# A change to a kernel

A Trainium2 kernel in Tile. Each change is traced through the code before it is run; then its result is given, and at the end why.

## The inputs

From the reference program:

~~~python
D_MODEL = 1024
BATCH = 1
SEQ = 256
DEPTH = 1
CHUNK = 64
EPS = 1e-6
RWKV_HEAD = 64
RWKV_HEADS = 8
RWKV_WIDTH = RWKV_HEADS * RWKV_HEAD
DECAY_LORA = 64
ICLR_LORA = 64
GATE_LORA = 128
GN_EPS = 64e-5
MLSTM_HEADS = 4
MLSTM_DK = 64
MLSTM_DV = 128
MLSTM_QK = MLSTM_HEADS * MLSTM_DK
MLSTM_WIDTH = MLSTM_HEADS * MLSTM_DV
CONV_WIDTH = 4
GATE_SOFTCAP = 15.0
MIX_WIDTH = RWKV_WIDTH + MLSTM_WIDTH
RWKV_COLS = 3 * RWKV_WIDTH + DECAY_LORA + ICLR_LORA + GATE_LORA
MLSTM_COLS = 2 * MLSTM_QK + 2 * MLSTM_WIDTH + 2 * MLSTM_HEADS
IN_COLS = RWKV_COLS + MLSTM_COLS
N_GROUPS = 4
EXPERTS_PER_GROUP = 8
N_EXPERTS = N_GROUPS * EXPERTS_PER_GROUP
TOP_K = 2
D_EXPERT = 256
DEPTH_2 = 2
N_EVEN = (DEPTH_2 + 1) // 2
N_ODD = DEPTH_2 // 2
GLA_HEADS = 4
GLA_DK = 64
GLA_DV = 128
GLA_RANK = 16
GLA_TAU = 16.0
GLA_CHUNK = 64
GLA_QK = GLA_HEADS * GLA_DK
GLA_V = GLA_HEADS * GLA_DV
SWA_HEADS = 8
SWA_KV_HEADS = 2
SWA_HEAD_DIM = 64
SWA_GROUP = SWA_HEADS // SWA_KV_HEADS
WINDOW = 128
def setup_inputs(seed=0):
    out = dict(first_inputs(seed))
    for name, value in second_inputs(seed + 1).items():
        if name != "x":
            out[name + "_2"] = value
    return out
def setup_inputs(seed=0):
    import zlib
    import numpy as np
    out = dict(_drawn_inputs(seed))
    spreads = {}
    factors = {'ada_b': 4.535,
     'mix_norm_w': 8.0,
     'rwkv_w_up': 25.304,
     'rwkv_k_k': 200.0,
     'rwkv_k_a': 4.478,
     'rwkv_gn_w': 64.0,
     'rwkv_gn_b': 200.0,
     'mlstm_conv_b': 200.0,
     'mlstm_i_b': 64.0,
     'mlstm_hn_w': 64.0,
     'ffn_norm_w': 34.528,
     'moe_b_group': 64.0,
     'moe_b_router': 64.0,
     'final_norm_w': 2.718,
     'gla_b_gate_2': 8.0,
     'gla_norm_w_2': 23.933,
     'attn_sinks_2': 200.0,
     'rwkv_w0': 8.0,
     'mlstm_conv_w': 8.0,
     'mlstm_f_b': 8.0,
     'ada_b_2': 2.956,
     'rel_bias_2': 20.594,
     'pool_scale_2': 5.947}
    for name, (base, spread) in spreads.items():
        noise = np.random.default_rng([zlib.crc32(name.encode()), seed]).standard_normal(out[name].shape)
        drawn = base * np.exp(spread * noise) if base else spread * noise
        out[name] = __import__('jax').numpy.asarray(drawn.astype(out[name].dtype))
    for name, factor in factors.items():
        out[name] = (out[name] * factor).astype(out[name].dtype)
    return out
~~~

## The kernel

This version passes the check below. Parts that the changes do not touch are left out, as marked.

~~~python
from contextlib import ExitStack
import numpy as np
import concourse.bass as bass
import concourse.tile as tile
from concourse import mybir
from concourse._compat import with_exitstack
F32 = mybir.dt.float32
F32R = mybir.dt.float32r
BF16 = mybir.dt.bfloat16
U32 = mybir.dt.uint32
I32 = mybir.dt.int32
AF = mybir.ActivationFunctionType
ALU = mybir.AluOpType
AX = mybir.AxisListType
PSUM = bass.MemoryType.PSUM
T = 256
D = 1024
EPS = 1e-6
GN_EPS = 64e-5
DECAY = float(np.exp(-0.5))
NEG = -1e30
LEVELS = (16, 32)
NWSLOT = 8
NSPLIT = 3
# ... lines 25 to 30 stand in the diff
    ("rwkv_k_a", 4), ("rwkv_r_k", 4), ("rwkv_gn_w", 4), ("rwkv_gn_b", 4), ("mlstm_conv_w", 16),
    ("mlstm_conv_b", 4), ("mlstm_hn_w", 4),
    ("norm_w_2", 32), ("gla_b_gate_2", 2), ("gla_norm_w_2", 1), ("pool_scale_2", 8),
]
VEC_OFF = {}
_o = 0
for _n, _r in VEC_ROWS:
    VEC_OFF[_n] = _o
    _o += _r
assert _o <= 128
def shape_constants():
    parts = []
    off = {}
    def put(name, a):
        a = np.asarray(a, np.float32)
        full = np.zeros((128, a.shape[1]), np.float32)
        full[: a.shape[0]] = a
        off[name] = (sum(p.shape[1] for p in parts), a.shape[1])
        parts.append(full)
    i = np.arange(128)
    j64 = np.arange(64)
    put("ident", np.eye(128))
    same = (i[:, None] // 64 == i[None, :] // 64).astype(np.float32)
    put("hsel", (i[:, None] // 64 == np.arange(2)[None, :]).astype(np.float32))
    put("late", np.zeros((128, 0)))
    put("bd", same)
    put("bdc", np.eye(128) - same / 64.0)
    s = (i % 64)[:, None]
    t = j64[None, :]
    strict = (t > s).astype(np.float32)
    incl = (t >= s).astype(np.float32)
    put("mask_si", np.concatenate([strict, incl], 1))
    put("eye64", (t == s).astype(np.float32))
    low = np.arange(16)[None, :] > np.arange(16)[:, None]
    put("neg_low16", np.broadcast_to(-low.astype(np.float32).reshape(1, 256), (128, 256)))
    for l in LEVELS:
        put(f"lev{l}", ((s // (2 * l) == t // (2 * l)) & (s // l < t // l)).astype(np.float32))
    rst = np.ones((128, T), np.float32)
    rst[:, ::64] = 0.0
    put("reset64", rst)
    put("negmask", np.where(i[:, None] <= np.arange(T)[None, :], 0.0, NEG))
    put("triu", (i[:, None] <= i[None, :]).astype(np.float32))
    put("striu", (i[:, None] < i[None, :]).astype(np.float32))
    put("iota32", np.broadcast_to(np.arange(32), (128, 32)))
    put("slots", np.broadcast_to(np.where(np.arange(32) < CAP, np.arange(32), -7), (128, 32)))
    put("gla_mask", incl)
    dist = np.arange(128)
    big = 16 + (np.log(np.maximum(dist, 1) / 16.0) / np.log(8.0) * 16).astype(np.int32)
    bucket = np.where(dist < 16, dist, np.minimum(big, 31))
    put("buckets", (np.arange(32)[:, None] == bucket[None, :]).astype(np.float32))
    put("ident_rev", np.eye(128)[::-1])
    put("pool", np.zeros((128, 0)))
    for w in (2, 4, 8, 16):
        t = np.arange(BAND)[None, :]
        d = t - i[:, None]
        win = ((d >= 0) & (d < w)).astype(np.float32)
        put(f"band{w}", win / np.float32(w) - (d == 0))
        t = t[:, :16]
        put(f"head{w}", win[:, :16] / np.minimum(t + 1, w).astype(np.float32) - (d[:, :16] == 0))
    return np.concatenate(parts, 1), off
CONST, COFF = shape_constants()
NEARLY, NCONST = COFF["late"][0], COFF["pool"][0]
class Net:
    def __init__(self, ctx, tc, I, const, out, dbg=None):
        self.tc, self.nc, self.I, self.out = tc, tc.nc, I, out
        self.dbg = dbg or {}
        self.cpool = ctx.enter_context(tc.tile_pool(name="const", bufs=1))
        self.wpool = ctx.enter_context(tc.tile_pool(name="wslots", bufs=NWSLOT))
        self.spool = ctx.enter_context(tc.tile_pool(name="wsplit", bufs=NSPLIT))
        self.tpool = ctx.enter_context(tc.tile_pool(name="work", bufs=NT4))
        self.mpool = ctx.enter_context(tc.tile_pool(name="misc", bufs=2))
        self.psum = ctx.enter_context(tc.tile_pool(name="psum", bufs=1, space=PSUM))
        self.dpool = ctx.enter_context(tc.tile_pool(name="scratch", bufs=1, space=bass.MemoryType.DRAM))
        self.const_ap = const
        self.lanes, self.done = [[], []], set()
# ... lines 106 to 116 left out
    def step(self, lane):
        name, gen = self.lanes[lane][0]
        if next(gen, None) is None:
            self.done.add(name)
            self.lanes[lane].pop(0)
# ... lines 122 to 124 left out
    def arrival(self):
        n = len(self.freed) - NWSLOT
        return max(self.loaded, self.freed[n] if n >= 0 else 0.0) + LOAD
    def fill(self, gap):
        end = self.now + gap
        while self.now < end:
# ... lines 131 to 137 left out
            else:
                break
        self.now = max(self.now, end)
    def need(self, *names):
        for n in names:
            lane = next((i for i in range(2) if any(m == n for m, _ in self.lanes[i])), None)
            while n not in self.done:
                self.step(lane)
    def hi(self, n=400):
        return self.tc.high_priority(offset=n)
    def dump(self, name, t, idx=None):
        if name in self.dbg:
            d = self.dbg[name]
            self.nc.gpsimd.dma_start(d if idx is None else d[idx], t)
# ... lines 152 to 154 left out
    def ps(self, name, tag="mm"):
        return self.psum.tile([128, 512], F32, name=name, tag=tag, bufs={"mm": 7, "ada": 1}[tag])
    def t4(self, name, dt=F32):
        return self.tpool.tile([128, 1024], dt, name=name, tag="t4")
# ... lines 159 to 163 left out
    def slot(self):
        self.loaded = self.arrival()
        self.freed.append(self.loaded)
        return self.wpool.tile([128, 2048], F32, name="w", tag="w")
# ... lines 168 to 171 left out
    def split(self, w, perm=None):
        nc = self.nc
        h = self.spool.tile([128, 1024], F32R, name="wh", tag="wh")
        l = self.spool.tile([128, 1024], F32R, name="wl", tag="wl")
        if perm is None:
            nc.scalar.copy(h, w)
            nc.vector.tensor_sub(l, w, h)
        else:
            (src, dst), n = perm, 1024 // 512
            for i in range(n):
                s = slice(i * 512, (i + 1) * 512)
                nc.scalar.copy(dst(h[:, s]), src(w[:, s]))
                nc.vector.tensor_sub(dst(l[:, s]), src(w[:, s]), dst(h[:, s]))
        return h, l
    def setup(self):
        nc, I = self.nc, self.I
# ... lines 188 to 218 left out
    def setup_rest(self):
        nc, I = self.nc, self.I
        cp = self.cpool
        small = lambda dst, src: self.small.append((dst, src))
# ... lines 223 to 235 left out
        for i, n in enumerate(("mlstm_i_b", "mlstm_f_b")):
# ... lines 237 to 242 left out
    def small_loads(self):
        for dst, src in self.small[:3]:
            self.nc.sync.dma_start(dst, src)
# ... lines 246 to 290 left out
    def ada_load(self, srcs, k):
        n = 2048 // len(srcs)
        w = self.slot()
        for i, ap in enumerate(srcs):
# ... lines 295 to 297 left out
    def ada_steps(self, which, srcs, rows, name, out):
# ... lines 299 to 309 left out
        self.ada_cols(acc, rows, name, out)
        yield 2.9
    def ada_cols(self, p, rows, name, out):
# ... lines 313 to 317 left out
        if rows:
# ... lines 319 to 321 left out
            for i, r0 in enumerate(rows):
# ... lines 323 to 335 left out
    def ada_vector(self, which, srcs, rows, name, out):
        nc = self.nc
        acc = None
        for k in range(8):
            w = self.ada_load(srcs, k)
            acc = w if acc is None else acc
# ... lines 342 to 353 left out
        self.ada_cols(p, rows, name, out)
    def ada_gate(self, m, half, name):
        g = self.t4(name)
        for i in range(2):
            p = self.ps("pgate")
            for j in range(4):
                o = 8 * half + 4 * i + j
                self.mm(p[:, j * 128:(j + 1) * 128], m[:, o:o + 1].to_broadcast([128, 128]), self.c("ident"),
                        start=True, stop=True)
            self.nc.scalar.copy(g[:, i * 512:(i + 1) * 512], p)
        return g
# ... lines 365 to 396 left out
    def modulate(self, banks, scale, shift, parts=True):
        nc = self.nc
        H = []
# ... lines 400 to 402 left out
        for b, p in enumerate(banks):
# ... lines 404 to 425 left out
    def cols(self, W, c0, n, perm=None, kcs=range(8)):
        self.jobs.append(self.col_pieces(W, c0, n, perm, kcs))
    def col_pieces(self, W, c0, n, perm, kcs):
        nc = self.nc
        per = 2048 // n
        v = W.rearrange("(k p) n -> p k n", p=128)
        for k0 in range(kcs.start, kcs.stop, per):
            w = self.slot()
# ... lines 434 to 440 left out
    def ahead(self, n=1):
        while len(self.pieces) < n and self.jobs:
            p = next(self.jobs[0], None)
            if p is None:
                self.jobs.pop(0)
            else:
                self.pieces.append(p)
    def piece(self):
        self.ahead(2)
        return self.pieces.pop(0)
# ... lines 451 to 453 left out
        for _ in range(n // 128):
# ... lines 455 to 469 left out
    def tok_steps(self, n, lhs, banks, start=True, stop=True):
        nc = self.nc
        for m in range(n // 2):
            for i, (kc, h, l) in enumerate(self.piece()):
# ... lines 474 to 483 left out
        for _ in gen:
# ... lines 485 to 503 left out
    def rwkv_prep(self, H, S):
# ... lines 505 to 515 left out
        for _ in range(4):
            next(kg)
        self.fill(0)
        def up(w, rhs, evac, name):
# ... lines 520 to 527 left out
        up(wa_up[0:64, :], th[0:64, :], lambda h, p: nc.scalar.activation(
            sw[:, h * T:(h + 1) * T], p, AF.Sigmoid, bias=self.vec("rwkv_w0", h)), "pw")
        av = self.t4("av")
        up(wa_up[64:128, :], lora[64:128, 0:T], lambda h, p: nc.scalar.activation(
# ... lines 532 to 575 left out
        self.need("r")
# ... lines 577 to 579 left out
        def gate():
            g = S["g"] = self.t4("g")
            up(g_up, sgd, lambda h, p: nc.scalar.copy(g[:, h * T:(h + 1) * T], p), "pg")
        S["gate"] = gate
# ... lines 584 to 597 left out
    def rwkv_core(self, S):
# ... lines 599 to 608 left out
        def pairs(cp, hh, o):
            src = (bt, kt)[o]
            p = self.ps("pab")
            for hp in range(4):
                for cc in range(2):
                    c = 2 * cp + cc
                    self.mm(p[P(cc), hp * 128:(hp + 1) * 128], ch(src, hp, c)[P(hh)],
# ... lines 616 to 631 left out
        def chores():
            def turned(src, dst):
                for cp in range(2):
                    p = self.ps("ptk")
                    for hp in range(4):
                        nc.tensor.transpose(p[:, hp * 128:(hp + 1) * 128], src(hp)[:, cp * 128:cp * 128 + 128], ident)
                    nc.scalar.copy(dst(cp), p.rearrange("p (u j) -> p u j", j=64))
                    yield
            def tok(n):
                t = t512[n] = self.t4("tk" + n).rearrange("p (cp u j) -> p cp u j", cp=2, j=64)
                src = S[n]
                yield from turned(lambda hp: src[:, hp * T:(hp + 1) * T], lambda cp: t[:, cp])
# ... lines 644 to 648 left out
            self.need("v")
# ... lines 650 to 677 left out
        for j in range(1, 15):
# ... lines 679 to 684 left out
            if j % 5 == 4:
                next(chore, None)
# ... lines 687 to 706 left out
        for cp in range(2):
# ... lines 708 to 713 left out
            next(chore, None)
# ... lines 715 to 721 left out
        for li, lev in enumerate(LEVELS):
            lm = self.c(f"lev{lev}")[:, None, :].to_broadcast([128, 8, 64])
            last = li == len(LEVELS) - 1
            for cp in range(2):
                p = product("pg", cp, aab, U)
                nc.vector.tensor_mul(u8(G, cp), p.rearrange("p (u s) -> p u s", s=64), lm)
                self.fill(0.5)
            next(chore, None)
            for cp in range(2):
                half = slice(cp * 512, (cp + 1) * 512)
                pu = product("pu", cp, Tm, G)
                pt = None if last else product("pt", cp, G, Tm)
                nc.vector.tensor_sub(U[:, half], U[:, half], pu)
                if not last:
                    nc.vector.tensor_sub(Tm[:, half], Tm[:, half], pt)
                next(chore, None)
                self.fill(0.5)
        for _ in chore:
            pass
        vt, bk, kk = t512["v"], t512["bt"], t512["kt"]
        W = []
        for cp in range(2):
# ... lines 744 to 752 left out
            w = self.t4("W")
            for half in range(2):
                p = self.ps("pw")
                for ui in range(4):
                    u = 4 * half + ui
# ... lines 758 to 761 left out
                nc.scalar.activation(w[:, half * 512:(half + 1) * 512], p, AF.Copy, scale=-1.0)
                self.fill(1.2)
            W.append(w.rearrange("p (u x j) -> p u x j", x=2, j=64))
# ... lines 765 to 768 left out
        for cc in range(2):
            cps = [cp for cp in range(2) if 2 * cp + cc in (1, 2)]
            p = self.ps("pm")
            for hp in range(4):
                for hh in range(2):
                    cp = cps[0]
                    u = 2 * hp + hh
                    self.mm(p[P(hh), hp * 64:(hp + 1) * 64], W[cp][P(cc), u, 0], bk[P(cc), cp, u],
# ... lines 777 to 782 left out
            for i, cp in enumerate(cl):
                for hp in range(4):
                    for hh in range(2):
# ... lines 786 to 789 left out
                        self.mm(o, bk[P(cc), cp, u], W[cp][P(cc), u, 1], start=False, stop=True,
                                         skip_group_check=True)
            for i, cp in enumerate(cl):
# ... lines 793 to 796 left out
            for i, cp in enumerate(cl):
                for hp in range(4):
                    for hh in range(2):
                        u = 2 * hp + hh
                        self.mm(p[P(hh), (i * 4 + hp) * 64:(i * 4 + hp + 1) * 64], W[cp][P(cc), u, 0],
                                         ABK[cp, hh][P(cc), 0, hp, 1], start=True, stop=True)
            for i, cp in enumerate(cl):
# ... lines 804 to 810 left out
            p = self.ps("py")
            for hp in range(4):
                for hh in range(2):
                    for cp in range(2):
                        u = 2 * hp + hh
                        o = p[P(hh), (hp * 2 + cp) * 64:(hp * 2 + cp + 1) * 64]
                        self.mm(o, W[cp][P(cc), u, 1], ABK[cp, hh][P(cc), 0, hp, 1],
# ... lines 818 to 826 left out
        for c in range(1, 4):
            zn = zt[:, c % 2]
            lam = S["lam"][:, :, c - 1:c].to_broadcast([128, 4, 64])
            if Z is None:
# ... lines 831 to 916 left out
    def mlstm_core(self, S):
# ... lines 918 to 932 left out
        u = m("gu", 4)
# ... lines 934 to 949 left out
        at = m("ga", 4)
# ... lines 951 to 1042 left out
    def add_gated(self, banks, c, ss=None):
# ... lines 1044 to 1046 left out
        for a in range(2):
            nc.vector.tensor_mul(t[:, a * 512:(a + 1) * 512], banks[a], self.gate[:, cols])
        for a in range(2):
            nc.vector.tensor_add(self.x[:, a, cols], self.x[:, a, cols], t[:, a * 512:(a + 1) * 512])
            if ss is not None:
                self.squares(ss, a, c, self.x[:, a, cols])
    def out_proj_half(self, W, H, half, banks, start, ss=None):
        for c in range(2):
            self.cols(W, c * 512, 512, kcs=range(4 * half, 4 * half + 4))
# ... lines 1056 to 1066 left out
        nc, I = self.nc, self.I
# ... lines 1068 to 1159 left out
        one_hot(0, 8)
        S["xg"] = self.gather(S, 0)
        one_hot(8, 24)
        nc.vector.reciprocal(wt[:, :, 0:1], wt[:, :, 0:1])
        nc.vector.tensor_mul(wt[:, :, 1:2], wt[:, :, 0:1], e1)
        nc.vector.tensor_mul(w8, w8, wt[:, :, :, None].to_broadcast([128, 2, 2, 8]))
        nc.vector.tensor_add(b8, w8[:, :, 0], w8[:, :, 1])
        cw = S["cw"] = small("cw", 2, 32)
        nc.vector.tensor_mul(cw.rearrange("p a (g e) -> p a g e", g=4), b8[:, :, None, :].to_broadcast([128, 2, 4, 8]), ohb)
        mx1 = S["mx"] = small("omx", 1)
        nc.vector.tensor_reduce(mx1, pos.rearrange("p a e -> p (a e)"), axis=AX.X, op=ALU.max)
        return S
    def gather(self, S, g):
        xg = [self.t4("xg") for _ in range(2)]
        cols = slice(g * 128, g * 128 + 256)
        for jp in range(4):
            p = self.ps("pxg")
            for i in range(2):
                j = 2 * jp + i
                n = 0
                for a in range(2):
                    for part in (S["xh"], S["xl"]):
                        self.mm(p[:, i * 256:(i + 1) * 256], part[a][:, j * 128:(j + 1) * 128], S["OH"][a][:, cols],
                                start=(i == 0 and n == 0), stop=(n == 3), skip_group_check=True)
                        n += 1
            for i in range(2):
                j = 2 * jp + i
                o = xg[j // 4][:, (j % 4) * 256:(j % 4 + 1) * 256]
                sc, sh = S["scale"][:, j:j + 1], S["shift"][:, j:j + 1]
                if i == 0:
                    self.nc.vector.tensor_scalar(o, p[:, 0:256], sc, sh, op0=ALU.mult, op1=ALU.add)
                else:
                    self.nc.scalar.activation(o, p[:, 256:512], AF.Identity, scale=sc, bias=sh)
        return xg
    def slot_weights(self, S):
        nc = self.nc
        ow = [self.t4("OHw") for _ in range(2)]
        for a in range(2):
            nc.gpsimd.tensor_tensor(ow[a].rearrange("p (e s) -> p e s", s=32),
                                    S["OH"][a].rearrange("p (e s) -> p e s", s=32),
                                    S["cw"][:, a, :, None].to_broadcast([128, 32, 32]), op=ALU.mult)
        yield
        OT = S["OT"] = [self.t4("OT", F32R) for _ in range(2)]
        for q in range(4):
            p = self.ps("pot")
            for i in range(2):
                g = 2 * q + i
                for a in range(2):
                    self.mm(p[:, i * T + a * 128:i * T + a * 128 + 128], S["OH"][a][:, g * 128:(g + 1) * 128],
                            self.ident_r, start=True, stop=True)
            nc.scalar.copy(OT[q // 2][:, (q % 2) * 512:(q % 2 + 1) * 512], p)
        cwp = self.ps("pcw")
        for g in range(8):
            for a in range(2):
                self.mm(cwp[:, g:g + 1], ow[a][:, g * 128:(g + 1) * 128], self.ones[:, 0:1],
                        start=(g == 0 and a == 0), stop=(a == 1), skip_group_check=True)
        cws = S["cws"] = self.mpool.tile([128, 8], F32, name="cws", tag="cws", bufs=1)
        nc.vector.tensor_copy(cws, cwp[:, 0:8])
        p = self.ps("pov")
        nc.tensor.transpose(p[0:1, 0:128], S["mx"], self.c("ident"))
        m1 = self.mpool.tile([1, 1], F32, name="om1", tag="om1", bufs=1)
        nc.vector.tensor_reduce(m1, p[0:1, 0:128], axis=AX.X, op=ALU.max)
        fi = S["flag"] = self.mpool.tile([1, 1], I32, name="ofl", tag="ofl", bufs=1)
        nc.vector.tensor_scalar(fi, m1, CAP - 0.5, None, op0=ALU.is_gt)
        yield
    def overflow(self, S, gate):
        nc, tc, I = self.nc, self.tc, self.I
        mp = self.mpool
        pos, cw = S["pos"], S["cw"]
        fl = nc.values_load(S["flag"][0:1, 0:1], engines=mybir.ALL_ENGINES, min_val=0, max_val=1)
        with tc.If(fl != 0):
            co = mp.tile([128, 2, 32], F32, name="cwo", tag="cwo", bufs=1)
            nc.vector.scalar_tensor_tensor(co, pos, CAP - 0.5, cw, op0=ALU.is_gt, op1=ALU.mult)
            cd = self.dpool.tile([32, 128, 2], F32, name="cwo_d")
            nc.gpsimd.dma_start(cd.rearrange("e p a -> p a e"), co, allow_slow_non_contiguous=True)
# ... lines 1235 to 1240 stand in the diff
                for w, n in ((wg, "moe_w_gate"), (wu, "moe_w_up")):
                    for i in range(2):
                        nc.gpsimd.dma_start(w[i].rearrange("p (o q) -> p o q", o=1),
                                            I[n][0, bass.ds(e, 1)].rearrange("o (p j) n -> p o (j n)", j=8)
                                            [:, :, i * 1024:(i + 1) * 1024])
                for i in range(2):
                    nc.gpsimd.dma_start(wd[i].rearrange("p (o n) -> p o n", o=1),
                                        I["moe_w_down"][0, bass.ds(e, 1)][:, i * 128:(i + 1) * 128]
                                        .rearrange("o p n -> p o n"))
# ... lines 1250 to 1274 stand in the diff
                                             start=(k == 0), stop=(k == 1))
                        s = slice(c * 512, (c + 1) * 512)
                        nc.vector.tensor_add(yo[a][:, s], yo[a][:, s], py)
# ... lines 1278 to 1323 stand in the diff
            nc.vector.tensor_mul(t, sg, p[:, 0:256])
            nc.vector.tensor_mul(t, t, p[:, 256:512])
            return t
        def down(g, t):
            pT = self.ps("paT")
            for k in range(2):
                nc.tensor.transpose(pT[:, k * 128:(k + 1) * 128], t[:, k * 128:(k + 1) * 128], self.c("ident"))
            aT = self.t1("aT")
            nc.scalar.copy(aT, pT[:, 0:256])
            yh, yl = self.t4("mh", F32R), self.t4("ml", F32R)
            cwg = S["cws"][:, g:g + 1]
            for c in range(2):
                py = self.ps("pyd")
# ... lines 1337 to 1348 stand in the diff
                    o = S["OT"][g // 4][:, (g % 4) * T + a * 128:(g % 4) * T + a * 128 + 128]
                    self.mm(acc[a, c], o, yh[:, s], start=(g == 0), stop=False)
                    self.mm(acc[a, c], o, yl[:, s], start=False, stop=(g == 7))
                if g == 7:
# ... lines 1353 to 1359 stand in the diff
            gate_up(g, 0, p)
            if g == 0:
                next(weights)
            if g > 0:
                down(g - 1, prev)
            gate_up(g, 1, p)
            prev = act(p)
            if g == 0:
                next(weights)
            if g % 2 == 1 and g < 7:
                S["xg"] = self.gather(S, g + 1)
            next(chores, None)
            self.hook(g)
        down(7, prev)
    def final_norm(self, ss, w_row, out):
        for a in range(2):
            self.nc.vector.scalar_tensor_tensor(out(a), self.x[:, a], self.rstd(ss, a), w_row, op0=ALU.mult, op1=ALU.mult)
    def attn_consts(self):
        nc, I = self.nc, self.I
        cp = self.cpool
        self.sink = cp.tile([128, 8], F32, name="sink")
        nc.gpsimd.dma_start(self.sink, I["attn_sinks_2"].to_broadcast([128, 8]))
        self.wglr = cp.tile([128, 8, 16], F32, name="wglr")
        nc.gpsimd.dma_start(self.wglr, I["attn_w_in_2"][0].rearrange("(k p) n -> p k n", p=128)[:, :, 1536:1552])
        self.wgg = cp.tile([16, 256], F32, name="wgg")
        nc.gpsimd.dma_start(self.wgg, I["gla_w_gate_2"][0])
        self.gmask = cp.tile([128, 64], I32, name="gmask")
        nc.vector.tensor_copy(self.gmask, self.c("gla_mask"))
        rb = cp.tile([32, 8], F32, name="relb")
        nc.gpsimd.dma_start(rb, I["rel_bias_2"])
        yield
        p = self.ps("prb")
        self.mm(p[:, 0:8], self.c("buckets")[0:32, :], rb, start=True, stop=True)
        bv = cp.tile([128, 8], F32, name="bvec")
        nc.vector.tensor_copy(bv, p[:, 0:8])
        rows = self.t4("brow")
        nc.gpsimd.memset(rows[0:8, 0:384], NEG)
        p = self.ps("prr")
        self.mm(p[0:8, 0:128], bv, self.c("ident_rev"), start=True, stop=True)
        nc.vector.tensor_copy(rows[0:8, 128:256], p[0:8, 0:128])
        brow = self.dpool.tile([8, 384], F32, name="brow_d")
        nc.gpsimd.dma_start(brow, rows[0:8, 0:384])
        yield
        self.bias_d = self.dpool.tile([2, 128, 1024], F32, name="bias_d")
        for i in range(2):
            f = self.t4("bflip")
            src = bass.AP(tensor=brow.tensor, offset=brow.offset + 4 * i * 384, ap=[[1, 128], [384, 4], [1, 256]])
            nc.gpsimd.dma_start(f.rearrange("p (h k) -> p h k", h=4), src)
            yield
            t = self.t4("bias")
            for j in range(2):
                p = self.ps("pbf")
                self.mm(p, self.c("ident_rev"), f[:, j * 512:(j + 1) * 512], start=True, stop=True)
                nc.scalar.copy(t[:, j * 512:(j + 1) * 512], p)
            nc.gpsimd.dma_start(self.bias_d[i], t)
    def load_bias(self):
        t = [self.t4("bias") for _ in range(2)]
        for i in range(2):
            self.nc.gpsimd.dma_start(t[i], self.bias_d[i])
        return t
    def attn_in(self, H, S):
        nc, I = self.nc, self.I
        W = I["attn_w_in_2"][0]
        self.cols(W, 2064, 256)
        src = lambda t: t.rearrange("p (g i d) -> p i g d", g=2, i=4)
        dst = lambda t: t.rearrange("p (i g d) -> p i g d", g=2, i=4)
        self.cols(W, 1552, 512, (src, dst))
        for c0 in (0, 512, 1024):
            self.cols(W, c0, 512)
        self.ahead(1)
        p = self.ps("pgl")
        for kc in range(8):
            self.mm(p[0:16, 0:T], self.wglr[:, kc], H[kc // 4][0][:, (kc % 4) * T:(kc % 4 + 1) * T],
                             start=(kc == 0), stop=(kc == 7))
# ... lines 1434 to 1466 left out
        for _ in range(2):
# ... lines 1468 to 1496 left out
        def gate():
# ... lines 1498 to 1505 left out
        self.later("gg", gate())
    def gla(self, S):
# ... lines 1508 to 1511 left out
        at = self.t4("gat")
# ... lines 1513 to 1589 left out
        self.need("gg")
# ... lines 1591 to 1595 left out
    def swa(self, S, bias):
# ... lines 1597 to 1648 left out
        live = {}
        for n in range(len(order) + 3):
            if n < 8:
                live[n] = scores(*order[n])
            if 0 <= n - 3 < 8:
                values(*order[n - 3], live.pop(n - 3)[0])
# ... lines 1655 to 1660 left out
    def row_pieces(self, W, r0):
        nc = self.nc
        for half in range(2):
            w = self.slot()
            r = r0 + half * 256
            nc.sync.dma_start(w.rearrange("p (k n) -> p k n", k=2), W[r:r + 256, :].rearrange("(k p) n -> p k n", p=128))
            for k in range(2):
                h, l = self.split(w[:, k * 1024:(k + 1) * 1024])
                yield [(half * 2 + k, h, l)]
# ... lines 1670 to 1675 left out
    def mlp(self, H, ss, last):
# ... lines 1677 to 1679 left out
        for g in range(9):
# ... lines 1681 to 1696 left out
            if pend is not None:
                gp, ph, pl = pend
                def half(kc, h, l, c):
# ... lines 1700 to 1707 left out
                for _ in range(2 if gp == 7 else 4):
                    (kc, h, l), = self.piece()
                    for c in range(2):
                        half(kc, h, l, c)
            pend = cur
        ends = [self.piece()[0] for _ in range(2)]
        for c in range(2):
            for kc, h, l in ends:
                half(kc, h, l, c)
            self.add_gated([banks[0, c], banks[1, c]], c, ss)
        return r
    def pool_load(self):
        I = self.I
# ... lines 1721 to 1723 left out
        w = self.pool_w = self.slot()
# ... lines 1725 to 1757 left out
                h, l = (t[:, o:o + 256] for t in WS[c])
                for a in range(2):
                    ts = slice(o + a * 128, o + a * 128 + 128)
                    ob = banks[c][a][:, (gi % 2) * 256:(gi % 2 + 1) * 256]
                    self.mm(ob, hh[c][:, ts], h, start=(kc == 0 and gi % 2 == 0), stop=False, skip_group_check=True)
                    self.mm(ob, hh[c][:, ts], l, start=False, stop=False, skip_group_check=True)
                    self.mm(ob, hl[c][:, ts], h, start=False, stop=(kc == 1), skip_group_check=True)
            if gi % 2:
                self.add_gated(banks[c], c, ss)
        for gi in range(6):
            if gi < 4:
                pooled(gi)
            if gi > 1:
                product(gi - 2)
    def ada1(self, a, b, name, out, tokens=True):
        W = self.I["ada_w"][0]
        srcs = [W[:, 1024 * a:1024 * a + 1024], W[:, 1024 * b:1024 * b + 1024]] if b != a + 1 else \
            [W[:, 1024 * a:1024 * a + 2048]]
        self.later(name, self.ada_steps(0, srcs, [2 * a, 2 * b] if tokens else None, name, out), lane=1)
    def ada2(self, l, s, name, out):
        W = self.I["ada_w_2"][l, s]
        r = 12 + 6 * (2 * l + s)
        def steps():
            yield from (self.ada_vector if l else self.ada_steps)(1, [W[:, 0:2048]], [r, r + 2], name, out)
            out["sc"] = self.combine(out["m"], "norm_w_2", (2 * l + s) * 8, name + "s")
        self.later(name, steps(), lane=1)
    def ada2_gates(self, l, name, out):
        r = 12 + 12 * l + 4
        srcs = [self.I["ada_w_2"][l, s][:, 2048:3072] for s in range(2)]
        self.later(name, (self.ada_vector if l else self.ada_steps)(1, srcs, [r, r + 6], name, out), lane=1)
    def run(self):
        nc, I = self.nc, self.I
        A = {n: {} for n in ("m", "g1", "f", "00", "g20", "01", "10", "g21", "11")}
        self.setup()
        gen = self.ada_steps(0, [I["ada_w"][0][:, 0:2048]], [0, 2], "ada_m", A["m"])
        self.setup_rest()
        next(gen), next(gen)
        ss = self.ss()
        for a in range(2):
            for c in range(2):
                self.squares(ss, a, c, self.x[:, a, c * 512:(c + 1) * 512])
        xt = self.turn(self.normed(ss))
        self.all(gen)
        W = I["w_in"][0]
        for c0, n in ((1536, 256), (512, 512), (0, 512), (1024, 512), (1792, 512), (2304, 512), (2816, 512)):
            self.cols(W, c0, n)
        self.ahead(1)
        p = self.ps("pvec")
        nc.tensor.transpose(p[:, 0:8], self.mixw, self.c("ident")[0:8, 0:8])
        m = A["m"]["m"]
        sc = self.cpool.tile([128, 8], F32, name="sc_m")
        nc.vector.scalar_tensor_tensor(sc, m[:, 8:16], 1.0, p[:, 0:8], op0=ALU.add, op1=ALU.mult)
        H = self.modulate(xt, sc, m)
        self.setup_vectors()
        S, M = {}, {}
        self.later("mg", self.mlstm_gates(H, M))
        self.later("r", self.mixer_steps("r", 512, 0, H, S))
        self.later("v", self.mixer_steps("v", 512, 8, H, S))
        self.later("mqk", self.mlstm_qk(H, M))
        self.later("mv", self.mlstm_v(H, M))
        self.later("mo", self.mlstm_o(H, M))
        self.ada1(2, 5, "g1", A["g1"])
        self.ada1(3, 4, "f", A["f"], tokens=False)
        self.ada2(0, 0, "ada00", A["00"])
        self.ada2_gates(0, "gates20", A["g20"])
        self.ada2(0, 1, "ada01", A["01"])
        self.mark("H")
        self.rwkv_prep(H, S)
        self.mark("prep")
        Y = self.rwkv_core(S)
        self.mark("core")
        S["gate"]()
        yr = self.rwkv_out(S, Y)
        self.dump("yr", yr)
        self.mark("out")
# ... lines 1833 to 1851 stand in the diff
        mf = A["f"]["m"]
        scf = self.cpool.tile([128, 8], F32, name="sc_f")
        nc.vector.scalar_tensor_tensor(scf, mf[:, 8:16], 1.0, self.fnw, op0=ALU.add, op1=ALU.mult)
        R = self.route(ss, scf, mf)
        R["gate"] = A["g1"]["m"]
        ss = self.ss()
        late = {}
        def hook(g):
            if g == 4:
                late["fw"] = self.bcast_row(I["final_norm_w"].rearrange("(o d) -> o d", o=1), "fw")
            if g == 6:
                late["bias"] = self.load_bias()
        self.hook = hook
        self.moe(R, ss)
        self.dump("x2", self.x)
        y = [self.t4("y") for _ in range(2)]
        xn = [self.t4("xn") for _ in range(2)]
        sy = self.mpool.tile([128, 2], F32, name="sy", tag="sy", bufs=1)
        r1s = []
        for a in range(2):
            nc.vector.tensor_mul(y[a], self.x[:, a], late["fw"])
            junk = self.t4("junk")
            nc.scalar.activation(junk, y[a], AF.Square, accum_out=sy[:, a:a + 1])
            r1 = self.rstd(ss, a)
            r1s.append(r1)
            q = self.mpool.tile([128, 4], F32, name="q12", tag="q12", bufs=2)
            nc.vector.tensor_mul(q[:, 0:1], r1, r1)
            nc.vector.tensor_mul(q[:, 1:2], q[:, 0:1], sy[:, a:a + 1])
            self.first_half(q[:, 1:2])
            self.rsqrt(q[:, 2:3], q[:, 1:2])
            nc.vector.tensor_mul(q[:, 3:4], r1, q[:, 2:3])
            nc.vector.tensor_scalar(xn[a], y[a], q[:, 3:4], None, op0=ALU.mult)
        self.need("ada00")
        H = self.modulate(self.turn(xn), A["00"]["sc"], A["00"]["m"])
        for a in range(2):
            nc.scalar.activation(self.x[:, a], y[a], AF.Copy, scale=r1s[a])
        self.dump("x3", self.x)
        S = {}
        self.attn_in(H, S)
        osw = self.swa(S, late["bias"])
        self.dump("os", osw)
        self.need("gqk", "gv", "gates20")
        self.gate = self.ada_gate(A["g20"]["m"], 0, "g00")
        HH = [None, self.split_act(osw)]
        banks = {}
        self.later("po", self.out_proj_half(I["attn_w_out_2"][0], HH, 1, banks, True))
        og = self.gla(S)
        self.dump("og", og)
        self.need("po")
        HH[0] = self.split_act(og)
        ss = self.ss()
        self.all(self.out_proj_half(I["attn_w_out_2"][0], HH, 0, banks, False, ss))
        self.dump("x4", self.x)
        self.mlp_announce(I["mlp_w1_2"][0], I["mlp_w2_2"][0])
        self.ahead(1)
        self.need("ada01")
        self.gate = self.ada_gate(A["g20"]["m"], 1, "g01")
        H = self.norm_T(ss, A["01"]["sc"], A["01"]["m"])
        ss = self.ss()
        self.ada2(1, 0, "ada10", A["10"])
        self.ada2_gates(1, "gates21", A["g21"])
        self.ada2(1, 1, "ada11", A["11"])
        def last():
            self.need("ada10", "gates21")
            self.pool_load()
            g = self.ada_gate(A["g21"]["m"], 0, "g10")
            self.nc.gpsimd.tensor_tensor(g, g, self.pool_scale, op=ALU.mult)
            return g
        gate = self.mlp(H, ss, last)
        self.dump("x5", self.x)
        self.gate = gate
        xn = self.normed(ss)
        ss = self.ss()
        self.pool_mixer(xn, A["10"]["sc"], ss)
        self.dump("x6", self.x)
        self.mlp_announce(I["mlp_w1_2"][1], I["mlp_w2_2"][1])
        self.ahead(1)
        self.need("ada11")
        self.gate = self.ada_gate(A["g21"]["m"], 1, "g11")
        H = self.norm_T(ss, A["11"]["sc"], A["11"]["m"])
# ... lines 1932 to 1943 left out
_INS = ['x', 'c', 'ada_w', 'ada_b', 'mix_norm_w', 'w_in', 'rwkv_mu', 'rwkv_w0', 'rwkv_w_up', 'rwkv_a0', 'rwkv_a_up',
        'rwkv_g_up', 'rwkv_k_k', 'rwkv_k_a', 'rwkv_r_k', 'rwkv_gn_w', 'rwkv_gn_b', 'mlstm_conv_w', 'mlstm_conv_b',
        'mlstm_i_b', 'mlstm_f_b', 'mlstm_hn_w', 'w_out', 'ffn_norm_w', 'moe_w_group', 'moe_b_group', 'moe_w_router',
        'moe_b_router', 'moe_w_gate', 'moe_w_up', 'moe_w_down', 'final_norm_w', 'c_2', 'norm_w_2', 'ada_w_2',
# ... lines 1948 to 1950 left out
def kernel(**inputs):
# ... lines 1952 to 1955 left out
    for name in _INS:
        a = np.ascontiguousarray(inputs[name])
        arrays[f"in_{name}_dram"] = a
        args[name] = nc.dram_tensor(f"in_{name}_dram", a.shape, mybir.dt.from_np(a.dtype), kind="ExternalInput").ap()
    arrays["in_const_dram"] = CONST
    const = nc.dram_tensor("in_const_dram", CONST.shape, F32, kind="ExternalInput").ap()
    out = nc.dram_tensor("out_0_dram", _OUTS[0][0], F32, kind="ExternalOutput").ap()
# ... lines 1963 to 1966 left out
~~~

## The check

Each version is built for the chip and then run in the instruction-level simulator with its race detector on. The run must end, and the outputs must be finite and agree with the reference within bounds. A version can fail by a data race, a semaphore race, a deadlock, NaN or inf, wrong values, a read of memory that it has not written, or a refusal by the build. The simulator fills memory that was never written with NaN and refuses most reads of bytes that still belong to an earlier tile. Tile gives a tile its slot at its first write; tiles of one tag take their slots in the order in which the code first writes them, while other ready work may be reordered; a deadlock over slots is found when the kernel is built.

## Change 1, to the kernel above

~~~diff
--- before.py
+++ after.py
@@ -25,6 +25,7 @@
 LOAD = 2.91
 NT4 = 22
 CAP = 32
+MOE_AHEAD = 5
 BAND = 143
 VEC_ROWS = [
     ("rwkv_mu", 14), ("rwkv_w0", 4), ("rwkv_a0", 4), ("rwkv_k_k", 4),
@@ -1235,6 +1236,8 @@
             yo = [self.t4("yov") for _ in range(2)]
             for a in range(2):
                 nc.vector.memset(yo[a], 0.0)
+            pg, pT, py = (self.ps(n) for n in ("pog", "poT", "poy"))
+            t = self.t4("ovt")
             with tc.For_i(0, 32, 1) as e:
                 part = lambda t: self.spool.tile([128, 1024], F32, name="wo", tag=t)
                 wg, wu, wd = ([part("wh"), part("wl")] for _ in range(3))
@@ -1250,25 +1253,21 @@
                 cc = mp.tile([128, 1, 2], F32, name="ccol", tag="occ", bufs=1)
                 nc.gpsimd.dma_start(cc, cd[bass.ds(e, 1)].rearrange("o p a -> p o a"))
                 for a in range(2):
-                    pg = self.ps("pog")
                     for m, w in enumerate((wg, wu)):
                         for j in range(8):
                             o = (j % 4) * T + a * 128
                             self.mm(pg[:, m * 256:(m + 1) * 256], S["hT"][j // 4][:, o:o + 128],
                                              w[j // 4][:, (j % 4) * 256:(j % 4 + 1) * 256], start=(j == 0 and m == 0), stop=(j == 7),
                                              skip_group_check=True)
-                    t = self.t4("ovt")
                     sg, act, aT = t[:, 0:256], t[:, 256:512], t[:, 512:768]
                     nc.scalar.activation(sg, pg[:, 0:256], AF.Sigmoid)
                     nc.vector.tensor_mul(act, sg, pg[:, 0:256])
                     nc.vector.tensor_mul(act, act, pg[:, 256:512])
                     nc.vector.tensor_scalar(act, act, cc[:, 0, a:a + 1], None, op0=ALU.mult)
-                    pT = self.ps("poT")
                     for k in range(2):
                         nc.tensor.transpose(pT[:, k * 128:(k + 1) * 128], act[:, k * 128:(k + 1) * 128], self.c("ident"))
                     nc.scalar.copy(aT, pT[:, 0:256])
                     for c in range(2):
-                        py = self.ps("poy")
                         for k in range(2):
                             self.mm(py, aT[:, k * 128:(k + 1) * 128],
                                              wd[k][:, c * 512:(c + 1) * 512],
@@ -1278,46 +1277,67 @@
             for a in range(2):
                 nc.vector.tensor_mul(yo[a], yo[a], gate)
                 nc.vector.tensor_add(self.x[:, a], self.x[:, a], yo[a])
-    def moe_loads(self):
-        I = self.I
-        Wg, Wu, Wd = I["moe_w_gate"][0], I["moe_w_up"][0], I["moe_w_down"][0]
-        w = self.moe_w = {}
-        def rows(W, key):
-            w[key] = self.slot()
-            self.nc.sync.dma_start(w[key], W.rearrange("(p j) n -> p (j n)", j=8))
-        def down(e):
-            w["d", e] = self.slot()
-            self.nc.sync.dma_start(w["d", e].rearrange("p (k n) -> p k n", k=2), Wd[e].rearrange("(k p) n -> p k n", p=128))
+    def moe_order(self):
         for g in range(9):
             for ep in range(2):
                 if g < 8:
                     for e in (4 * g + 2 * ep, 4 * g + 2 * ep + 1):
-                        rows(Wg[e], ("g", e))
-                        yield
-                        rows(Wu[e], ("u", e))
-                        yield
+                        yield "gate", e
+                        yield "up", e
                 if g > 0 and ep == 0:
                     for e in range(4 * g - 4, 4 * g):
-                        down(e)
-                        yield
+                        yield "down", e
+    def moe_loads(self):
+        nc, I = self.nc, self.I
+        self.moe_w, self.moe_free = {}, NWSLOT
+        for n, (kind, e) in enumerate(self.moe_order()):
+            spare = 0 <= n - NWSLOT < MOE_AHEAD
+            while not spare and self.moe_free == 0:
+                yield
+            W = I["moe_w_" + kind][0, e]
+            src = W.rearrange("(k p) n -> p k n", p=128) if kind == "down" else \
+                W.rearrange("(h p j) n -> p h (j n)", h=1, j=8)
+            if spare:
+                if n - NWSLOT < NSPLIT:
+                    w = [self.spool.tile([128, 1024], F32, name="we", tag=t) for t in ("wh", "wl")]
+                else:
+                    w = [self.t4("we") for _ in range(2)]
+                for h in range(2):
+                    v = src[:, h] if kind == "down" else src[:, 0, h * 1024:(h + 1) * 1024]
+                    nc.sync.dma_start(w[h], v)
+            else:
+                w = self.slot()
+                self.moe_free -= 1
+                if kind == "down":
+                    nc.sync.dma_start(w.rearrange("p (k n) -> p k n", k=2), src)
+                else:
+                    nc.sync.dma_start(w, src[:, 0])
+                w = [w[:, 0:1024], w[:, 1024:2048]]
+            self.moe_w[kind, e] = (w, spare)
+            yield
+    def moe_use(self, kind, e, half):
+        w, spare = self.moe_w[kind, e]
+        return w[half]
+    def moe_done(self, *keys):
+        for k in keys:
+            self.moe_free += not self.moe_w.pop(k)[1]
+        while self.moe_free > 0:
+            if next(self.expert_loads, self) is self:
+                break
     def moe(self, S, ss):
         nc = self.nc
-        w = self.moe_w
         acc = {(a, c): self.ps("pacc") for a in range(2) for c in range(2)}
         chores = self.attn_consts()
         weights = self.slot_weights(S)
-        def more(n):
-            for _ in range(n):
-                next(self.expert_loads, None)
         def gate_up(g, ep, p):
             for j in range(8):
                 for m in range(2):
                     for e in (2 * ep, 2 * ep + 1):
                         lo = (j % 4) * 256 + (g % 2) * 128 + 32 * e
                         self.mm(p[32 * e:32 * e + 32, m * 256:(m + 1) * 256], S["xg"][j // 4][:, lo:lo + 32],
-                                w["gu"[m], 4 * g + e][:, j * 256:(j + 1) * 256],
+                                self.moe_use(("gate", "up")[m], 4 * g + e, j // 4)[:, (j % 4) * 256:(j % 4 + 1) * 256],
                                 start=(j == 0 and m == 0), stop=(j == 7), skip_group_check=True)
-            more(4)
+            self.moe_done(*((k, 4 * g + 2 * ep + i) for i in range(2) for k in ("gate", "up")))
         def act(p):
             sg, t = self.t1("sgm"), self.t1("actm")
             nc.scalar.activation(sg, p[:, 0:256], AF.Sigmoid)
@@ -1337,12 +1357,12 @@
                 for k in range(2):
                     for e in range(4):
                         self.mm(py[32 * e:32 * e + 32, :], aT[:, k * 128 + 32 * e:k * 128 + 32 * e + 32],
-                                w["d", 4 * g + e][:, k * 1024 + c * 512:k * 1024 + (c + 1) * 512],
+                                self.moe_use("down", 4 * g + e, k)[:, c * 512:(c + 1) * 512],
                                 start=(k == 0), stop=(k == 1))
                 s = slice(c * 512, (c + 1) * 512)
                 nc.scalar.activation(yh[:, s], py, AF.Copy, scale=cwg)
                 nc.vector.scalar_tensor_tensor(yl[:, s], py, cwg, yh[:, s], op0=ALU.mult, op1=ALU.subtract)
-            more(4)
+            self.moe_done(*(("down", 4 * g + e) for e in range(4)))
             for c in range(2):
                 s = slice(c * 512, (c + 1) * 512)
                 for a in range(2):
@@ -1353,7 +1373,7 @@
                     self.add_gated([acc[a, c] for a in range(2)], c, ss)
         prev = None
         for g in range(8):
-            if g == 1:
+            if g == 2:
                 self.gate = self.ada_gate(S["gate"], 1, "g_f")
                 self.overflow(S, self.gate)
             p = self.ps("pgu")
@@ -1833,19 +1853,19 @@
         HH, banks = [self.split_act(yr), None], {}
         self.need("mg", "mqk", "mv", "mo")
         core, po = self.mlstm_core(M), self.out_proj_half(I["w_out"][0], HH, 0, banks, True)
+        self.need("g1")
+        self.gate = self.ada_gate(A["g1"]["m"], 0, "g_m")
         for _ in core:
             next(po, None)
-        self.need("g1")
-        self.gate = self.ada_gate(A["g1"]["m"], 0, "g_m")
         self.all(po)
         self.dump("ym", M["out"])
         HH[1] = M["parts"]
         ss = self.ss()
         self.expert_loads = self.moe_loads()
-        for _ in range(3):
+        for _ in range(NWSLOT - 4):
             next(self.expert_loads)
         self.all(self.out_proj_half(I["w_out"][0], HH, 1, banks, False, ss))
-        for _ in range(4):
+        for _ in range(4 + MOE_AHEAD):
             next(self.expert_loads)
         self.dump("x1", self.x)
         self.need("f")
~~~

### Trace

1. The hunks in order.
- `MOE_AHEAD = 5` is a new constant.
- `overflow`: `pg`, `pT`, `py` (tag "mm") and `t` (tag "t4") are made once before `For_i`, not per `a`/`c`.
- `moe_order`/`moe_loads`: same weight order. Eight loads go to "w" slots, and loads 8 to 12 go to spares in tags "wh"/"wl" and "t4".
- `moe_use`/`moe_done`: half lookup and a free-slot count replace `more(4)`.
- `gate_up` and `down` index through `moe_use`.
- `overflow` and gate `g_f` move from `g == 1` to `g == 2`.
- `run`: `need("g1")` and `ada_gate` go before `mlstm_core`; the prefetch is 4 loads, then 9.

2. The first question is whether the generator keeps in step with its callers. `moe_free` starts at 8. `moe_order` gives n=0..7 as gate/up of experts 0 to 3, n=8..11 as gate4, up4, gate5, up5, n=12..15 as down0..down3, and n=16..19 as gate6, up6, gate7, up7. `spare = 0 <= n - NWSLOT < MOE_AHEAD` holds for n=8..12. The calls total 4 + (4 + 5) = 13, so exactly n=0..12 are issued: eight slots and five spares. `moe_free` is then 0.

3. First trips. `gate_up(0,0)` uses n=0..3 and frees 4, so n=13..16 load. `gate_up(0,1)` frees 4, so n=17..20 load. `gate_up(1,0)` uses n=8..11, all spare, and frees none. `down(0)` uses n=12..15, one of them spare, frees 3, and n=21..23 load. `gate_up(1,1)` needs n=16..19, which are present, and frees 4, so n=24..27 load. `gate_up(2,0)` needs n=20..23, present. From there four are consumed and four loaded per call, eight in flight.
   At the end there are 96 loads. `next(self.expert_loads, self) is self` breaks when the generator is exhausted; its ordinary yields give None. `down(7)` pops the last four keys after both `c` trips have used them. No key is missing or popped early.

4. Addresses. A gate source is `(h p j) n -> p h (j n)` with h=1, giving [128,1,2048]. Spare halves take columns 0:1024 and 1024:2048. The reader takes half `j // 4` at `(j % 4) * 256`, so j=5 reads half 1 at 256, which is old column 1280 = 5*256. A down source is [128,2,1024]; `src[:, h]` is k=h and the reader takes half k at `c * 512`. Every spare is 128x1024 F32 and is fully written. DMA from sync is a plain copy without a cast, legal for HWDGE.

5. Do the spool spares collide with `overflow`? n=8,9,10 take all three buffers of "wh" and of "wl" (`NSPLIT = 3`). Their last readers are in `gate_up(1,0)`. `overflow` wants all three of both tags, and now stands at `g == 2`, after those readers. The t4 spares n=11 and n=12 end at `gate_up(1,0)` and `down(0)`, also before it. At `g == 1` this would have been circular; the move removes that.

6. PSUM at `g == 2`: the four `acc` banks have been written since `down(0)`. "mm" has 7, leaving 3. `overflow` has exactly `pg`, `pT`, `py`. The `pgu` tile of g=1 is read by `act` before, and the `pgu` of g=2 comes after. `pgate` and `pxg` are released after their copies. Three fit.
   Reuse within the loop: `pg` at a=1 overwrites the a=0 values after the sigmoid and the two multiplies have read them. Tile tracks that as WAR, and the back edge is a full barrier. `py` with `start=(k == 0)` clears its own bank each time, as the Trainium skill's PSUM page states for first_mm. `pT` holds two transposes side by side that never accumulate. `t` is fully rewritten in each used range before reading. This closes.

7. Moving `overflow` later: it adds to `self.x`, and `add_gated` happens at g=7. It reads `S["hT"]`, `pos`, `cw`, `flag`; `flag` is written at the second `next(weights)` in g=0. `self.gate` for the final `add_gated` is still `g_f`. Values are kept.

8. Moving `ada_gate`: `g_m` is written from `A["g1"]["m"]` after `need("g1")`. Its reader is `add_gated` in the second half of the output projection. `po` has not started when its `pgate` banks are used, so PSUM pressure is lower than before. One t4 buffer lives through `mlstm_core`; the t4 peak there lies in left-out lines.

9. Can the "w" ring close a cycle? Before, 3 + 4 = 7 slots were held when `self.need("f")` ran; now all 8 are. If an "f" step still had to call `ada_load`, its slot would wait for gate/up 0, whose readers need `xg`, hence `route`, hence "f". That would be a deadlock. "f" is second in lane 1, right behind "g1", and lane 1 is drained by `fill` through `rwkv_prep`, `rwkv_core` and `rwkv_out`. The fill bodies and most fill counts are left out, so completion of "f" is likely but not proven. Later ada steps are no cycle: they would wait for slots that the last `gate_up` and `down` calls free without them.

10. During the output projection 4 slots are held and 4 rotate. Each 512-column half needs one slot per `c`, so it runs. Its splits finish before n=8 claims "wh"/"wl" in first-write order. A split inside `route` would be circular with the held spool spares, but its lines are left out.
    The t4 count around g=0: visible are `xh`/`xl` 4, `OH` 2, `OHw` 2, `OT` 2, `xg` 2, `hT` 2 if it has that tag, and spares 4. That is 18 of 22, with one or two for the chores. By `down(0)`, `OHw` and up5 are gone, so `mh`/`ml` fit.

11. Weighing: counts, indices, banks and release order agree on every printed line. The riskiest access is the spare tiles holding the whole of "wh"/"wl" against `overflow`, closed by `if g == 2`. The remaining risk is a deadlock through "f", or through t4 or spool use in unseen lines. The forecast is a pass.

Verdict before the run: it passes the check (chance of passing: 75 in 100).

### Result

The version passed the check.

## Why change 1 passed

A near version deadlocked:

~~~text
DeadlockException: Deadlock detected!
Tile pog_3253 (needed by I-3218, BassTileConditionalBlock from kernel.py::1231) is waiting for a slot of tag 'mm' of pool 'psum' (bufs=7); only 4 of that tag's slots are held (by pacc_2858, pacc_2859, pacc_2860, pacc_2861), but this control-flow block can't start until as many are free as its body uses.
Tile w_3358 (needed by I-3359, InstDMACopy from kernel.py::1316) is waiting for a slot of tag 'w' (without tag= or offset=, a tile's tag is its name) of pool 'wslots' (bufs=8); all of that tag's slots are held by w_2945, w_3075, w_3077, w_3079, w_3121, w_3123, w_3125, w_3127.
[cut]
~~~

From that version to this one:

~~~diff
--- before.py
+++ after.py
@@ -1237,4 +1237,6 @@
             for a in range(2):
                 nc.vector.memset(yo[a], 0.0)
+            pg, pT, py = (self.ps(n) for n in ("pog", "poT", "poy"))
+            t = self.t4("ovt")
             with tc.For_i(0, 32, 1) as e:
                 part = lambda t: self.spool.tile([128, 1024], F32, name="wo", tag=t)
@@ -1252,5 +1254,4 @@
                 nc.gpsimd.dma_start(cc, cd[bass.ds(e, 1)].rearrange("o p a -> p o a"))
                 for a in range(2):
-                    pg = self.ps("pog")
                     for m, w in enumerate((wg, wu)):
                         for j in range(8):
@@ -1259,5 +1260,4 @@
                                              w[j // 4][:, (j % 4) * 256:(j % 4 + 1) * 256], start=(j == 0 and m == 0), stop=(j == 7),
                                              skip_group_check=True)
-                    t = self.t4("ovt")
                     sg, act, aT = t[:, 0:256], t[:, 256:512], t[:, 512:768]
                     nc.scalar.activation(sg, pg[:, 0:256], AF.Sigmoid)
@@ -1265,10 +1265,8 @@
                     nc.vector.tensor_mul(act, act, pg[:, 256:512])
                     nc.vector.tensor_scalar(act, act, cc[:, 0, a:a + 1], None, op0=ALU.mult)
-                    pT = self.ps("poT")
                     for k in range(2):
                         nc.tensor.transpose(pT[:, k * 128:(k + 1) * 128], act[:, k * 128:(k + 1) * 128], self.c("ident"))
                     nc.scalar.copy(aT, pT[:, 0:256])
                     for c in range(2):
-                        py = self.ps("poy")
                         for k in range(2):
                             self.mm(py, aT[:, k * 128:(k + 1) * 128],
~~~

The likeliest break was PSUM in `overflow` once it moved to `if g == 2`. By then `down(0)` has written the four `acc` tiles. They live until `add_gated` at `g == 7`, so of the seven "mm" buffers only three are free.

Tile starts the `tc.If` block only when as many buffers are free as its body uses. This rule comes from the message: "can't start until as many are free as its body uses". The near version made its tiles inside the loop: `pg` and `pT` once per `a`, `py` once per `a` and `c`. That is 2 + 2 + 4 = 8 tiles per body. The message prints no requirement, and it cannot be eight buffers, since the kernel before this change made the same eight tiles with seven and passed; but three free were not enough. It names `pog_3253` as waiting, with only `pacc_2858` to `pacc_2861` holding slots. The block cannot wait those out, since the matmuls still to come into them need tiles of tag "mm" that the code first writes after the block's. The "w" wait is likely the knock-on.

`pg, pT, py = (self.ps(n) for n in ("pog", "poT", "poy"))` makes three tiles, each reused in order under Tile's dependencies, and three are free. The kernel before this change had the per-trip tiles too. There `if g == 1` ran `overflow` before `down(0)`, so no `acc` tile was yet written.

On a chip. No chip run of this version is shown, and a pass in the simulator leaves that open.

The trace in hindsight. The forecast was right. Step 6 decided it: four `acc` banks held, seven buffers, three left, exactly `pg`, `pT`, `py`. It did not state that a conditional block cannot start until as many buffers are free as its body uses, which is why the number left free matters at the block's start. Recounting gives 96 loads, 13 initial calls, 13 mixer slots and 18 visible t4 buffers, as the trace has them. Steps 8, 9 and 10 leaned on left-out lines for the t4 peak, the progress of "f" and splits inside `route`. The pass settles that none of these deadlocks the build; it does not show by what margin.

To carry over. When a conditional block moves past the first write of long-lived accumulators, count the PSUM tiles its whole body makes, trips of its Python `for` loops included but not those of `For_i`, against the buffers those accumulators leave free, because Tile starts the block only when as many buffers are free as its body uses. Tiles made per trip can raise that number above what is left, up to the whole tag; tiles made once and reused keep it small.
